# Hand-over of the low-part weight splits and their shared ready count between the Pool and Vector engines, around the attention phase

A Trainium2 kernel in raw Bass, reviewed for correctness before it was run.

## The reference

~~~python
import jax, jax.numpy as jnp
from jax import lax
import numpy as np
D_MODEL = 1024
BATCH = 1
SEQ = 512
DEPTH = 2
RMS_EPS = 1e-6
NEG_INF = -1e30
Q_BLOCK = 128
GLA_HEADS = 4
GLA_DK = 64
GLA_DV = 128
GLA_GATE_RANK = 16
GLA_TAU = 16.0
GLA_CHUNK = 64
DSA_HEADS = 4
DSA_HEAD_DIM = 64
IDX_HEADS = 8
IDX_DIM = 32
DSA_TOPK = 256
MLA_HEADS = 4
MLA_Q_RANK = 192
MLA_KV_RANK = 128
MLA_NOPE_DIM = 64
MLA_ROPE_DIM = 32
MLA_V_DIM = 64
MLA_QK_DIM = MLA_NOPE_DIM + MLA_ROPE_DIM
ROPE_THETA = 10000.0
D_FF = 4 * D_MODEL
GLA_WIDTH = GLA_HEADS * GLA_DV
DSA_WIDTH = DSA_HEADS * DSA_HEAD_DIM
MLA_WIDTH = MLA_HEADS * MLA_V_DIM
D_MIX = GLA_WIDTH + DSA_WIDTH + MLA_WIDTH
IN_SPLITS = (
    GLA_HEADS * GLA_DK,
    GLA_HEADS * GLA_DK,
    GLA_WIDTH,
    GLA_WIDTH,
    GLA_GATE_RANK,
    DSA_WIDTH,
    DSA_WIDTH,
    DSA_WIDTH,
    IDX_HEADS * IDX_DIM,
    IDX_DIM,
    IDX_HEADS,
    MLA_Q_RANK,
    MLA_KV_RANK,
    MLA_ROPE_DIM,
)
D_IN = sum(IN_SPLITS)
kernel_name = "hybrid_gla_dsa_mla_parallel_heads"
def rms_norm(x, gain):
    xf = x.astype(jnp.float32)
    y = xf * lax.rsqrt(jnp.mean(xf * xf, axis=-1, keepdims=True) + RMS_EPS)
    return (y * gain.astype(jnp.float32)).astype(x.dtype)
def rotary(x, pos):
    half = x.shape[-1] // 2
    inv_freq = ROPE_THETA ** (-jnp.arange(half, dtype=jnp.float32) / half)
    ang = pos.astype(jnp.float32)[:, None] * inv_freq[None, :]
    cos = jnp.cos(ang)[None, :, None, :]
    sin = jnp.sin(ang)[None, :, None, :]
    xf = x.astype(jnp.float32)
    x1, x2 = xf[..., :half], xf[..., half:]
    return jnp.concatenate([x1 * cos - x2 * sin, x2 * cos + x1 * sin], axis=-1).astype(x.dtype)
def split_columns(proj):
    outs, start = [], 0
    for width in IN_SPLITS:
        outs.append(proj[..., start:start + width])
        start += width
    return outs
def gla_chunked(q, k, v, log_a):
    B, S, H, DK = q.shape
    DV = v.shape[-1]
    C = GLA_CHUNK
    N = S // C
    def chunks(t):
        return t.astype(jnp.float32).reshape(B, N, C, H, t.shape[-1]).transpose(0, 1, 3, 2, 4)
    qc = chunks(q) * (DK ** -0.5)
    kc, vc, gc = chunks(k), chunks(v), chunks(log_a)
    b = jnp.cumsum(gc, axis=3)
    b_end = b[:, :, :, -1:, :]
    q_dec = qc * jnp.exp(b)
    k_inv = kc * jnp.exp(-b)
    causal = jnp.tril(jnp.ones((C, C), dtype=bool))
    scores = jnp.where(causal, jnp.einsum('bnhcd,bnhsd->bnhcs', q_dec, k_inv), 0.0)
    o_intra = jnp.einsum('bnhcs,bnhsv->bnhcv', scores, vc)
    k_end = kc * jnp.exp(b_end - b)
    state_inc = jnp.einsum('bnhcd,bnhcv->bnhdv', k_end, vc)
    chunk_decay = jnp.exp(b_end[:, :, :, 0, :])
    def step(state, inp):
        dec, inc = inp
        return dec[..., None] * state + inc, state
    init = jnp.zeros((B, H, DK, DV), jnp.float32)
    _, s_prev = lax.scan(step, init, (jnp.moveaxis(chunk_decay, 1, 0), jnp.moveaxis(state_inc, 1, 0)))
    s_prev = jnp.moveaxis(s_prev, 0, 1)
    o = o_intra + jnp.einsum('bnhcd,bnhdv->bnhcv', q_dec, s_prev)
    return o.transpose(0, 1, 3, 2, 4).reshape(B, S, H, DV)
def to_blocks(t, nb):
    return jnp.moveaxis(t.reshape((t.shape[0], nb, Q_BLOCK) + t.shape[2:]), 1, 0)
def dsa_attention(q, k, v, iq, ik, iw):
    B, S, H, Dh = q.shape
    L = k.shape[1]
    top_k = min(DSA_TOPK, L // 4)
    nb = S // Q_BLOCK
    key_pos = jnp.arange(L)
    starts = jnp.arange(nb) * Q_BLOCK
    gather = jax.vmap(lambda table, idx: table[idx])
    scale = Dh ** -0.5
    def one_block(args):
        qb, iqb, iwb, t0 = args
        q_pos = t0 + jnp.arange(Q_BLOCK)
        rel = jax.nn.relu(jnp.einsum('bqhd,bsd->bqhs', iqb, ik))
        score = jnp.einsum('bqhs,bqh->bqs', rel, iwb).astype(jnp.float32)
        visible = key_pos[None, :] <= q_pos[:, None]
        score = jnp.where(visible[None], score, NEG_INF)
        _, idx = lax.top_k(score, top_k)
        valid = idx <= q_pos[None, :, None]
        k_sel = gather(k, idx)
        v_sel = gather(v, idx)
        logits = jnp.einsum('bqhd,bqkhd->bqhk', qb, k_sel).astype(jnp.float32) * scale
        logits = jnp.where(valid[:, :, None, :], logits, NEG_INF)
        p = jax.nn.softmax(logits, axis=-1).astype(v.dtype)
        return jnp.einsum('bqhk,bqkhd->bqhd', p, v_sel)
    out = lax.map(one_block, (to_blocks(q, nb), to_blocks(iq, nb), to_blocks(iw, nb), starts))
    return jnp.moveaxis(out, 0, 1).reshape(B, S, H, Dh)
def causal_block_attention(q, k, v):
    B, S, H, Dq = q.shape
    Dv = v.shape[-1]
    L = k.shape[1]
    nb = S // Q_BLOCK
    key_pos = jnp.arange(L)
    starts = jnp.arange(nb) * Q_BLOCK
    scale = Dq ** -0.5
    def one_block(args):
        qb, t0 = args
        q_pos = t0 + jnp.arange(Q_BLOCK)
        logits = jnp.einsum('bqhd,bshd->bhqs', qb, k).astype(jnp.float32) * scale
        visible = key_pos[None, :] <= q_pos[:, None]
        logits = jnp.where(visible[None, None], logits, NEG_INF)
        p = jax.nn.softmax(logits, axis=-1).astype(v.dtype)
        return jnp.einsum('bhqs,bshd->bqhd', p, v)
    out = lax.map(one_block, (to_blocks(q, nb), starts))
    return jnp.moveaxis(out, 0, 1).reshape(B, S, H, Dv)
def token_mix(h, pos, w_in, gla_gate_up, gla_gate_bias, gla_out_norm,
              dsa_q_norm, dsa_k_norm, dsa_out_norm,
              mla_q_latent_norm, mla_kv_latent_norm, mla_w_uq, mla_w_ukv,
              mla_q_norm, mla_k_norm, mla_out_norm, w_out):
    B, S, _ = h.shape
    proj = h @ w_in
    (g_q, g_k, g_v, g_gate, g_lr, d_q, d_k, d_v,
     i_q, i_k, i_w, m_cq, m_ckv, m_kr) = split_columns(proj)
    def heads(t, n):
        return t.reshape(B, S, n, t.shape[-1] // n)
    log_a = jax.nn.log_sigmoid((g_lr @ gla_gate_up + gla_gate_bias).astype(jnp.float32)) / GLA_TAU
    o_gla = gla_chunked(heads(g_q, GLA_HEADS), heads(g_k, GLA_HEADS),
                        heads(g_v, GLA_HEADS), heads(log_a, GLA_HEADS)).astype(h.dtype)
    o_gla = rms_norm(o_gla, gla_out_norm).reshape(B, S, GLA_WIDTH) * jax.nn.silu(g_gate)
    q_d = rms_norm(heads(d_q, DSA_HEADS), dsa_q_norm)
    k_d = rms_norm(heads(d_k, DSA_HEADS), dsa_k_norm)
    v_d = heads(d_v, DSA_HEADS)
    idx_w = i_w * ((IDX_HEADS * IDX_DIM) ** -0.5)
    o_dsa = dsa_attention(q_d, k_d, v_d, heads(i_q, IDX_HEADS), i_k, idx_w)
    o_dsa = rms_norm(o_dsa, dsa_out_norm).reshape(B, S, DSA_WIDTH)
    q_m = heads(rms_norm(m_cq, mla_q_latent_norm) @ mla_w_uq, MLA_HEADS)
    kv_m = heads(rms_norm(m_ckv, mla_kv_latent_norm) @ mla_w_ukv, MLA_HEADS)
    k_nope, v_m = kv_m[..., :MLA_NOPE_DIM], kv_m[..., MLA_NOPE_DIM:]
    k_rope = jnp.broadcast_to(m_kr[:, :, None, :], (B, S, MLA_HEADS, MLA_ROPE_DIM))
    q_m = rms_norm(q_m, mla_q_norm)
    k_m = rms_norm(jnp.concatenate([k_nope, k_rope], axis=-1), mla_k_norm)
    q_m = jnp.concatenate([q_m[..., :MLA_NOPE_DIM], rotary(q_m[..., MLA_NOPE_DIM:], pos)], axis=-1)
    k_m = jnp.concatenate([k_m[..., :MLA_NOPE_DIM], rotary(k_m[..., MLA_NOPE_DIM:], pos)], axis=-1)
    o_mla = causal_block_attention(q_m, k_m, v_m)
    o_mla = rms_norm(o_mla, mla_out_norm).reshape(B, S, MLA_WIDTH)
    return jnp.concatenate([o_gla, o_dsa, o_mla], axis=-1) @ w_out
def squared_relu_mlp(h, w_up, w_down):
    return jnp.square(jax.nn.relu(h @ w_up)) @ w_down
def setup_inputs(seed: int = 0) -> dict:
    key = jax.random.key(seed)
    ks = jax.random.split(key, 24)
    f32 = jnp.float32
    def dense(k, shape, fan_in, scale=1.0):
        return jax.random.normal(k, shape, f32) * (scale * fan_in ** -0.5)
    def gain(k, shape):
        return 1.0 + 0.02 * jax.random.normal(k, shape, f32)
    res_scale = (2 * DEPTH) ** -0.5
    return {
        "x": jax.random.normal(ks[0], (BATCH, SEQ, D_MODEL), f32),
        "attn_norm": gain(ks[1], (DEPTH, D_MODEL)),
        "w_in": dense(ks[2], (DEPTH, D_MODEL, D_IN), D_MODEL),
        "gla_gate_up": dense(ks[3], (DEPTH, GLA_GATE_RANK, GLA_HEADS * GLA_DK), GLA_GATE_RANK),
        "gla_gate_bias": 0.1 * jax.random.normal(ks[4], (DEPTH, GLA_HEADS * GLA_DK), f32),
        "gla_out_norm": gain(ks[5], (DEPTH, GLA_HEADS, GLA_DV)),
        "dsa_q_norm": gain(ks[6], (DEPTH, DSA_HEAD_DIM)),
        "dsa_k_norm": gain(ks[7], (DEPTH, DSA_HEAD_DIM)),
        "dsa_out_norm": gain(ks[8], (DEPTH, DSA_HEADS, DSA_HEAD_DIM)),
        "mla_q_latent_norm": gain(ks[9], (DEPTH, MLA_Q_RANK)),
        "mla_kv_latent_norm": gain(ks[10], (DEPTH, MLA_KV_RANK)),
        "mla_w_uq": dense(ks[11], (DEPTH, MLA_Q_RANK, MLA_HEADS * MLA_QK_DIM), MLA_Q_RANK),
        "mla_w_ukv": dense(ks[12], (DEPTH, MLA_KV_RANK, MLA_HEADS * (MLA_NOPE_DIM + MLA_V_DIM)), MLA_KV_RANK),
        "mla_q_norm": gain(ks[13], (DEPTH, MLA_QK_DIM)),
        "mla_k_norm": gain(ks[14], (DEPTH, MLA_QK_DIM)),
        "mla_out_norm": gain(ks[15], (DEPTH, MLA_HEADS, MLA_V_DIM)),
        "w_out": dense(ks[16], (DEPTH, D_MIX, D_MODEL), D_MIX, res_scale),
        "mlp_norm": gain(ks[17], (DEPTH, D_MODEL)),
        "w_up": dense(ks[18], (DEPTH, D_MODEL, D_FF), D_MODEL),
        "w_down": dense(ks[19], (DEPTH, D_FF, D_MODEL), D_FF, res_scale),
    }
def reference(x, attn_norm, w_in, gla_gate_up, gla_gate_bias, gla_out_norm,
              dsa_q_norm, dsa_k_norm, dsa_out_norm,
              mla_q_latent_norm, mla_kv_latent_norm, mla_w_uq, mla_w_ukv,
              mla_q_norm, mla_k_norm, mla_out_norm, w_out,
              mlp_norm, w_up, w_down):
    pos = jnp.arange(x.shape[1], dtype=jnp.int32)
    for l in range(DEPTH):
        h = rms_norm(x, attn_norm[l])
        x = x + token_mix(h, pos, w_in[l], gla_gate_up[l], gla_gate_bias[l], gla_out_norm[l],
                          dsa_q_norm[l], dsa_k_norm[l], dsa_out_norm[l],
                          mla_q_latent_norm[l], mla_kv_latent_norm[l], mla_w_uq[l], mla_w_ukv[l],
                          mla_q_norm[l], mla_k_norm[l], mla_out_norm[l], w_out[l])
        h = rms_norm(x, mlp_norm[l])
        x = x + squared_relu_mlp(h, w_up[l], w_down[l])
    return x
_drawn_inputs = setup_inputs
def setup_inputs(seed=0):
    import zlib
    import numpy as np
    out = dict(_drawn_inputs(seed))
    spreads = {}
    factors = {'gla_gate_bias': 3.843,
     'gla_out_norm': 6.698,
     'dsa_q_norm': 6.673,
     'dsa_k_norm': 6.726,
     'dsa_out_norm': 6.32,
     'mla_q_latent_norm': 7.266,
     'mla_kv_latent_norm': 4.711,
     'mla_q_norm': 6.879,
     'mla_k_norm': 7.346,
     'mla_out_norm': 5.911,
     'mlp_norm': 3.119}
    for name, (base, spread) in spreads.items():
        noise = np.random.default_rng([zlib.crc32(name.encode()), seed]).standard_normal(out[name].shape)
        drawn = base * np.exp(spread * noise) if base else spread * noise
        out[name] = __import__('jax').numpy.asarray(drawn.astype(out[name].dtype))
    for name, factor in factors.items():
        out[name] = (out[name] * factor).astype(out[name].dtype)
    return out
~~~

## The kernel before

This version failed with a semaphore race:

~~~text
SemaphoreRace: DVE (I-6406) increments semaphore 134:lo_ready from 27 to 28 and is not ordered after SP (I-8355)'s wait for it >= 27, which can be met by Pool (I-210) (incremented it to 27) and also by this update: on hardware the wait may pass after either.
~~~

Parts that the change does not touch are left out, as marked.

~~~python
from contextlib import ExitStack
import numpy as np
import concourse.bass as bass
from concourse import mybir
F32 = mybir.dt.float32
F32R = mybir.dt.float32r
ALU = mybir.AluOpType
ACT = mybir.ActivationFunctionType
P = 128
T = 512
D = 1024
KB = D // P
TB = T // P
DEPTH = 2
D_FF = 4096
EPS = 1e-6
NEG = -1e30
TAKEN = -3e38
GLA_H, GLA_DK, GLA_DV, RANK, TAU, CHUNK = 4, 64, 128, 16, 16.0, 64
H, DH = 4, 64
IDX_H, IDX_D = 8, 32
MIXED = [0, 1, 6, 7, 2, 3, 4, 5]
MIX_OF = [("gla", 0), ("gla", 1), ("out", 0), ("out", 1), ("gla", 2), ("gla", 3), ("out", 2), ("out", 3), ("out", 4)]
TOPK = min(256, T // 4)
SEL_AT = {1: 0, 2: 2 * P, 3: 5 * P, 4: 9 * P}
Q_RANK, KV_RANK, NOPE, ROPE = 192, 128, 64, 32
QK = NOPE + ROPE
NCHUNK = T // CHUNK
_WIDTHS = [256, 256, 512, 512, RANK, 256, 256, 256, IDX_H * IDX_D, IDX_D, IDX_H, Q_RANK, KV_RANK, ROPE]
_C = np.concatenate([[0], np.cumsum(_WIDTHS)]).tolist()
GQ, GK, GV, GG, GLR, DQ, DK, DV, IQ, IK, IW, CQ, CKV, KR, D_IN = _C
UNITS = ["iq0", "iq1", "small", "dv", "dv", "dv", "cq", "ckv", "dq0", "dq1", "dk0", "dk1",
         "gq0", "gq1", "gk0", "gk1", "gg0", "gg1", "gg2", "gg3", "gv", "gv", "gv", "gv"]
N_IN = len(UNITS)
N_OUT = KB
GROUPS = D_FF // (8 * P)
N_MLP = GROUPS * 16
N_UNIT = N_IN + N_OUT + N_MLP
AHEAD = 2
WARM = 16
POOL_LOW = range(6, N_IN - 1)
DVW = H * DH + IDX_H + RANK
DV_BLOCKS = [(0, 3), (3, 6), (6, 8)]
G_ATTN, G_MLP, G_BIAS, G_GLA, G_DQ, G_DK, G_DSA, G_QLAT, G_KVLAT, G_MQ, G_MK, G_MLA, G_MKN = (
    0, 8, 16, 18, 22, 23, 24, 26, 28, 29, 30, 31, 33)
W_GATE = 40
W_UQ = W_GATE + 256
W_UK = W_UQ + 2 * H * P
W_UV = W_UK + H * NOPE
N_PAR = W_UV + H * DH
C_ID = 0
C_BLK = C_ID + P
C_ROT = C_BLK + P
C_EPS = C_ROT + ROPE
C_GM = C_EPS + 1
C_CAUSAL = C_GM + P
C_SCAN = C_CAUSAL + T
C_COS = C_SCAN + T
N_CONST = C_COS + T
class Sem:
    def __init__(self, ctx, nc, name, per, start=0):
        self.sem = ctx.enter_context(nc.semaphore(name))
        self.per, self.start = per, start
    def at(self, layer, k):
        return self.sem, layer * self.per + (self.start + k + 1)
N_ATT = 2 * H * TB
LEAD, LAG, PLANES = 3, 2, 4
PAIR = 2 * TB
SCORE_SLOT = {2: 1}
OUT_SLOT = {1: 0, 6: 1}
STAT_SLOT = {j + 2 + half: 2 * pr + half for j, pr in OUT_SLOT.items() for half in range(2)}
CHOSEN_SLOT = {2: 1, 4: 2, 5: 3}
GATE_SLOT = {6: 0, 7: 1, 27: 2, 28: 3}
N_MLA = H * TB
TURNING = [f"lg{j}" for j in range(LEAD)]
for _j in range(N_MLA):
    TURNING += [f"lg{_j + LEAD}"] if _j + LEAD < N_MLA else []
    TURNING += [f"gs{2 * SCORE_SLOT[_j] + i}" for i in range(2)] if _j in SCORE_SLOT else []
    TURNING += [f"gst{STAT_SLOT[_j]}"] if _j in STAT_SLOT else []
PAIR_LEAD = 4
TAIL = []
for _j in range(N_MLA - PAIR_LEAD, N_ATT):
    if _j % 2 == 0 and _j + PAIR_LEAD < N_ATT:
        TAIL += [(f"lg{i}", (3, 7, 2, 6)[i % 4]) for i in (_j + PAIR_LEAD, _j + PAIR_LEAD + 1)]
    if _j % PAIR == LAG + 3:
        TAIL += [(f"aost{_j // PAIR - 1}", 6)]
TAIL += [("aost3", 7), ("aost4", 3)]
LATE, SOON = slice(0, P), slice(P, T)
def part_of(j):
    pr, r = divmod(j % N_MLA, 2 * TB)
    qb, hp = divmod(r, 2)
    return pr, (TB - 1 - qb if j >= N_ATT - PAIR else qb), hp
USES = (
# ... lines 94 to 112 left out
NO_FILL = ("ao0", "ao1", "ao2", "ao3", "ao4")
class Banks:
    def __init__(self, ctx, nc):
# ... lines 116 to 120 left out
        self.t = [ctx.enter_context(nc.psum_tensor(f"bank{b}", [P, T], F32)) for b in range(8)]
        self.fill = [ctx.enter_context(nc.semaphore(f"bank{b}_filled")) for b in range(8)]
        self.free = [ctx.enter_context(nc.semaphore(f"bank{b}_freed")) for b in range(8)]
# ... lines 124 to 138 left out
NORMS = (["cqst", "ckvst", "dqst0", "mqst0", "dqst1", "mqst1", "dkst0", "mqst2", "dkst1", "mqst3"]
         + ["mkst0", "mkst1"] + [f"gst{h}" for h in range(GLA_H)]
         + [f"aost{b}" for b in range(5)])
N_NORM = len(NORMS)
VEC_LINKS = 400
ACT_LINKS = 2
def build_trunk(nc, x_in, stream, params, consts, out):
    with ExitStack() as ctx:
        base = nc.sbuf_base if isinstance(nc.sbuf_base, int) else nc.sbuf_base()
        slab = ctx.enter_context(nc.sbuf_tensor("slab", [P, 207 * 256], F32))
# ... lines 149 to 161 left out
        xgl, xl0 = place("xgl", [P, KB, T], F32R)
        raw, _ = place("raw", [P, 2, 1024])
        wh, _ = place("wh", [P, 2, 1024], F32R)
        wl, _ = place("wl", [P, 2, 1024], F32R)
        gqp, g0 = place("gqp", [P, GLA_H, T])
        kinv, _ = place("kinv", [P, 2, T])
# ... lines 168 to 195 left out
        lnb, _ = place("lnb", [P, T])
        rsb, _ = place("rsb", [P, 2, T])
        tf, _ = place("tf", [P, 2, T])
        rb, _ = place("rb", [P, T])
        glrs, _ = place("glrs", [P, T], at=pb0 + 2048)
        con, _ = place("con", [P, N_CONST])
        par, par0 = place("par", [P, N_PAR])
        pb2, _ = place("pb2", [P, 2, T], at=par0 + 4 * W_UQ)
        pt2, _ = place("pt2", [P, T], at=xh0 + 4 * MIXED[-1] * T)
        pt3, _ = place("pt3", [P, T], at=xl0 + 4 * MIXED[-1] * T)
        ones, _ = place("ones", [P, P])
        low_rows, _ = place("low_rows", [P, P])
        turn_rows, _ = place("turn_rows", [P, P])
        rcol, _ = place("rcol", [P, TB])
        rinv, _ = place("rinv", [P, N_ATT])
        iws, _ = place("iws", [P, 3, IDX_H])
        m8, _ = place("m8", [P, 3, 8])
        nb, _ = place("nb", [P, N_ATT])
        rsum, _ = place("rsum", [P, N_ATT])
        ident = con[:, C_ID:C_ID + P]
        cos = con[64:QK, C_COS:C_COS + T]
        sin = con[QK:P, C_COS:C_COS + T]
        blk = con[:, C_BLK:C_BLK + P]
        eps = con[:, C_EPS:C_EPS + 1]
        def causal(qb):
            return con[:, C_CAUSAL + (TB - 1 - qb) * P:C_CAUSAL + T]
        def probs(j, n=T):
            i = j % PLANES
            return pb[:, i, 0:n] if i < 2 else pb2[:, i - 2, 0:n]
        def probs_t(j, n=T):
            return (ptb[:, 0, 0:n], ptb[:, 1, 0:n], pt2[:, 0:n], pt3[:, 0:n])[j % PLANES]
        def opening_square(k):
            return (sqb, tf, rsb, e1)[k // 2][:, k % 2]
        def gain(c, lo=0, hi=P):
            return par[lo:hi, c:c + 1]
        B = Banks(ctx, nc)
        def S(name, per=1, start=0):
            return Sem(ctx, nc, name, per, start)
        x_loaded = [ctx.enter_context(nc.semaphore(f"x_loaded{d}")) for d in range(KB)]
        half_loaded = ctx.enter_context(nc.semaphore("half_loaded"))
        const_loaded = ctx.enter_context(nc.semaphore("const_loaded"))
        gains_loaded = ctx.enter_context(nc.semaphore("gains_loaded"))
        par_loaded = ctx.enter_context(nc.semaphore("par_loaded"))
        raw_loaded = [ctx.enter_context(nc.semaphore(f"raw_loaded{i}")) for i in range(2)]
        out_stored = ctx.enter_context(nc.semaphore("out_stored"))
        half_high = S("half_high", 0)
        half_low = S("half_low", 0)
        hi_ready = S("hi_ready", N_UNIT)
        lo_ready = S("lo_ready", N_UNIT, start=2)
        token_spent = S("token_spent", 5)
        x_ready = S("x_ready", 8 * GROUPS, start=8)
        xh_ready = S("xh_ready", 2 * KB)
        xl_ready = S("xl_ready", 2 * KB, start=1)
        sq_ready = S("sq_ready", 2 * KB)
        sq_summed = S("sq_summed", 2 * KB)
        rb_ready = S("rb_ready", 2)
        last_added = ctx.enter_context(nc.semaphore("last_added"))
        ones_ready = S("ones_ready", 0)
        rows_ready = S("rows_ready", 0)
        padded = S("padded", 2)
        zeroed = S("zeroed", 3)
        ik_ready = S("ik_ready", 4)
        kr_ready = S("kr_ready")
        rel_used = S("rel_used", 3 * IDX_H)
        gate_ready = S("gate_ready", 2)
        decay_ready = S("decay_ready", 2)
        exp_ready = S("exp_ready", 2)
        nsq_ready = S("nsq_ready", N_NORM)
        nrs_ready = S("nrs_ready", N_NORM, start=1)
        nrs_used = S("nrs_used", N_NORM, start=2)
        krsq_ready = S("krsq_ready")
        krg_ready = S("krg_ready")
        q_copied = S("q_copied", H)
        krb_ready = S("krb_ready")
        kend_ready = S("kend_ready", 2)
        gg_ready = S("gg_ready", GLA_H)
        p_ready = S("p_ready", 2 * H * TB)
        pn_ready = S("pn_ready", 2 * H * TB)
        weighed = S("weighed", 2 * H * TB, start=2)
        mixf_ready = S("mixf_ready", KB + 1)
        mixh_ready = S("mixh_ready", KB + 1)
        mix_ready = S("mix_ready", KB + 1)
        up_filled = [S(f"up_filled{b}", GROUPS * 4) for b in range(2)]
        up_freed = [S(f"up_freed{b}", GROUPS * 4, start=1) for b in range(2)]
        dn_filled = [S(f"down_filled{b}", GROUPS * 4) for b in range(2)]
        dn_freed = [S(f"down_freed{b}", GROUPS * 4, start=1) for b in range(2)]
        hh_ready = S("hh_ready", GROUPS * 8)
        hid_ready = S("hid_ready", GROUPS * 8)
        hl_ready = S("hl_ready", GROUPS * 8, start=2)
        vec_chain = S("vec_chain", VEC_LINKS)
        act_chain = S("act_chain", ACT_LINKS)
        block = ctx.enter_context(nc.Block())
        def unit_done(l, u):
            if u >= N_IN:
                return B.filled(l, f"out{u - N_IN}")
            if UNITS[u] == "dv":
                return B.filled(l, "dv3") if u == 5 else token_spent.at(l, u - 3)
            if UNITS[u] == "gv":
                return B.filled(l, "gv3") if u == 23 else token_spent.at(l, u - 20 + 2)
            return B.filled(l, UNITS[u])
        passed = ctx.enter_context(nc.semaphore("passed"))
        def alone(eng):
            eng.sem_inc(passed, 1)
        def by_chunk(bank):
            return bank.rearrange("p (c h q) -> p c h q", c=4, h=2)
        def norm_index(name):
            return NORMS.index(name)
        REL = [(qb, h) for qb in (3, 2, 1) for h in range(IDX_H)]
        def scores_of(qb):
            return sel[:, SEL_AT[qb]:SEL_AT[qb + 1]]
        @block.sync
        def _(sp):
            sp.dma_start(raw[:, 0, 0:T], stream[0][:, 0:T]).then_inc(half_loaded, 16)
            sp.dma_start(raw[:, 0, T:2 * T], stream[0][:, T:2 * T]).then_inc(raw_loaded[0], 16)
            for d in (2, 4, 6, 7):
                sp.dma_start(x[:, d], x_in[:, d]).then_inc(x_loaded[d], 16)
            sp.dma_start(raw[:, 1], stream[1]).then_inc(raw_loaded[1], 16)
            with sp.Fori(1, DEPTH * N_UNIT // 2) as i:
                for s in range(2):
                    sp.wait_ge(lo_ready.sem, 2 * i + (s + 1))
                    sp.dma_start(raw[:, s], stream[2 * i + s]).then_inc(raw_loaded[s], 16)
            for d in range(KB):
                if d == KB - 1:
                    sp.wait_ge(last_added, 1)
                else:
                    sp.wait_ge(*x_ready.at(DEPTH, d - KB))
                sp.dma_start(out[:, d], x[:, d]).then_inc(out_stored, 16)
            sp.wait_ge(out_stored, 16 * KB)
        @block.gpsimd
        def _(pool):
            pool.memset(ones[:], 1.0).then_inc(ones_ready.sem, 1)
            def sum_square(l, half, k):
                e = half * KB + k
                pool.wait_ge(*sq_ready.at(l, e))
                if k == 0:
                    alone(pool)
                    op = pool.tensor_copy(lnb[:], sqb[:, k % 2])
                else:
                    pool.wait_ge(*sq_summed.at(l, e - 1))
                    op = pool.tensor_tensor(lnb[:], lnb[:], sqb[:, k % 2], ALU.add)
                op.then_inc(sq_summed.sem, 1)
            pool.wait_ge(x_loaded[5], 16)
            pool.wait_ge(x_loaded[7], 16)
            pool.dma_start(con[:], consts).then_inc(const_loaded, 16)
            pool.dma_start(par[:, W_GATE:N_PAR], params[0][:, W_GATE:N_PAR]).then_inc(par_loaded, 16)
            for l in range(DEPTH):
                pool.wait_ge(*x_ready.at(l, -1))
                alone(pool)
                pool.memset(glrs[:], 0.0).then_inc(padded.sem, 1)
                pool.wait_ge(*padded.at(l, 0))
                alone(pool)
                pool.memset(cqn[QK:P, 1], 0.0).then_inc(padded.sem, 1)
                pool.wait_ge(*padded.at(l, 1))
                alone(pool)
                pool.memset(gqp[:], 0.0).then_inc(zeroed.sem, 1)
                pool.wait_ge(*lo_ready.at(l, POOL_LOW[0] + AHEAD - 1))
                for u in POOL_LOW:
                    pool.wait_ge(*hi_ready.at(l, u + AHEAD))
                    pool.tensor_tensor(wl[:, u % 2], raw[:, u % 2], wh[:, u % 2], ALU.subtract)\
                        .then_inc(lo_ready.sem, 1)
                    if u == 19:
                        pool.wait_ge(*B.filled(l, "mv1"))
                        alone(pool)
                    if u in (19, 21):
                        pool.memset(ke[:, (u - 19) // 2], 0.0).then_inc(zeroed.sem, 1)
                for k in range(KB):
                    sum_square(l, 1, k)
                final = l == DEPTH - 1
                if not final:
                    pool.wait_ge(*xl_ready.at(l, 2 * KB - 1))
                    pool.dma_start(par[:], params[l + 1]).then_inc(par_loaded, 16)
                def add_share(g, d):
                    pool.wait_ge(dn_freed[d % 2].sem, l * 16 + g * 4 + (d // 2 + 2))
                    pool.tensor_tensor(x[:, d], x[:, d], rsb[:, d % 2], ALU.add).then_inc(x_ready.sem, 1)
                with pool.Fori(0, GROUPS - 1) as g:
                    for d in range(KB):
                        add_share(g, d)
                for d in range(KB - final):
                    add_share(GROUPS - 1, d)
                    if d >= 1 and not final:
                        sum_square(l + 1, 0, d - 1)
                if not final:
                    sum_square(l + 1, 0, KB - 1)
        @block.tensor
        def _(pe):
            def weights_ready(l, u):
                pe.wait_ge(*lo_ready.at(l, u))
            def n_block(k):
                return slice(k * P, (k + 1) * P)
            def feature_unit(l, u, name, act_h, act_l, order=range(KB), before=None):
                s = u % 2
                if (l, u) != (0, 0):
                    weights_ready(l, u)
                pe.wait_ge(*B.vacant(l, name))
                bank = B[name]
                order = list(order)
                for n, k in enumerate(order):
                    if before is not None:
                        before(k)
                    wk_h, wk_l = wh[:, s, n_block(k)], wl[:, s, n_block(k)]
                    last = n == len(order) - 1
                    pe.matmul(bank[:], wk_l, act_h[:, k], start=(n == 0), stop=False)
                    pe.matmul(bank[:], wk_h, act_h[:, k], start=False, stop=False)
                    m = pe.matmul(bank[:], wk_h, act_l[:, k], start=False, stop=last)
                m.then_inc(*B.on_fill(name))
            def token_units(l, u0, blocks, width, stem, between=None):
                for i, (ka, kb) in enumerate(blocks):
# ... lines 403 to 405 left out
                    for tb in range(TB):
# ... lines 407 to 409 left out
                        for k in range(ka, kb):
                            c = (k - ka) * width
                            r_h, r_l = wh[:, s, c:c + width], wl[:, s, c:c + width]
                            a_h = xgh[:, k, tb * P:(tb + 1) * P]
                            a_l = xgl[:, k, tb * P:(tb + 1) * P]
# ... lines 415 to 435 left out
            for l in range(DEPTH):
# ... lines 437 to 662 left out
                FIRST_OUT = {N_ATT - 1: (0, 3), N_ATT: (3, 5)}
                def first_out(d, n0, n1):
                    s, name = (N_IN + d) % 2, f"out{d}"
                    if n0 == 0:
                        weights_ready(l, N_IN + d)
                        pe.wait_ge(*B.vacant(l, name))
                    for n in range(n0, n1):
                        k = MIXED[n]
                        pe.wait_ge(*mix_ready.at(l, n if n < KB - 1 else KB))
                        wk_h, wk_l = wh[:, s, n_block(k)], wl[:, s, n_block(k)]
                        pe.matmul(B[name][:], wk_l, xgh[:, k], start=(n == 0), stop=False)
                        pe.matmul(B[name][:], wk_h, xgh[:, k], start=False, stop=False)
# ... lines 675 to 724 left out
                for d in range(2, KB):
                    feature_unit(l, N_IN + d, f"out{d}", xgh, xgl, order=MIXED)
                def mlp_unit(s, waits, src_h, src_l, filled, before=None):
                    for w in waits:
                        pe.wait_ge(*w)
                    for k in range(KB):
                        if before is not None:
                            before(k)
                        pe.matmul(B.t[s][:], wl[:, s, n_block(k)], src_h[:, k], start=(k == 0), stop=False)
                        pe.matmul(B.t[s][:], wh[:, s, n_block(k)], src_h[:, k], start=False, stop=False)
                        m = pe.matmul(B.t[s][:], wh[:, s, n_block(k)], src_l[:, k], start=False, stop=(k == KB - 1))
                    m.then_inc(filled.sem, 1)
                def up_group(g, before=None):
                    with pe.Fori(0, 4) as p:
                        for s in range(2):
                            mlp_unit(s, [(lo_ready.sem, l * N_UNIT + g * 16 + p * 2 + (N_IN + N_OUT + s + 3)),
                                         (up_freed[s].sem, l * 16 + g * 4 + p + 1),
                                         (dn_freed[s].sem, l * 16 + g * 4 + 1)],
                                     xmh, xml, up_filled[s], before if s == 0 else None)
                def down_group(g):
# ... lines 745 to 749 left out
                    with pe.Fori(0, 4) as p:
                        for s in range(2):
                            mlp_unit(s, [(lo_ready.sem, l * N_UNIT + g * 16 + p * 2 + (N_IN + N_OUT + 8 + s + 3)),
                                         (up_freed[s].sem, l * 16 + g * 4 + 5),
                                         (dn_freed[s].sem, l * 16 + g * 4 + p + 1)],
# ... lines 755 to 769 left out
        def _(act):
# ... lines 771 to 774 left out
            def split(s, loads):
                act.wait_ge(raw_loaded[s], 16 * loads)
                act.activation(wh[:, s], raw[:, s], ACT.Copy).then_inc(hi_ready.sem, 1)
            act.preload_act_table_set("natural_log_exp_and_others")
            def gained_high(k, dst, g):
# ... lines 780 to 790 left out
            act.wait_ge(half_loaded, 16)
            act.activation(wh[:, 0, 0:T], raw[:, 0, 0:T], ACT.Copy).then_inc(half_high.sem, 1)
            act.wait_ge(gains_loaded, 16)
            for k in range(KB):
                if k == 1:
                    act.wait_ge(raw_loaded[0], 16)
                    act.activation(wh[:, 0, T:2 * T], raw[:, 0, T:2 * T], ACT.Copy).then_inc(hi_ready.sem, 1)
                act.wait_ge(x_loaded[k], 16)
                gained_high(k, xgh, G_ATTN)
# ... lines 800 to 805 left out
            for l in range(DEPTH):
# ... lines 807 to 811 left out
                def next_unit(u):
                    act.wait_ge(*unit_done(l, u))
                    split(u % 2, l * (N_UNIT // 2) + ((u + AHEAD) // 2 + 1))
                def square(name, src, rows=slice(0, P), wait=None):
                    if wait is not None:
# ... lines 817 to 855 left out
                def tasks(u):
# ... lines 857 to 955 left out
                    if u == 22:
                        for tb in range(TB):
                            act.wait_ge(*B.filled(l, f"gv{tb}"))
                            act.activation(gvt[:, tb], B[f"gv{tb}"][:], ACT.Copy, scale=rcol[:, tb:tb + 1])\
                                .then_inc(*B.on_read(f"gv{tb}"))
                for u in range(N_IN):
                    if (l, u) != (0, 0):
                        next_unit(u)
# ... lines 964 to 1015 left out
                for d in range(KB):
                    next_unit(N_IN + d)
                    act.wait_ge(*B.freed(l, f"out{d}"))
                    gained(l, 1, d, xmh, G_MLP)
# ... lines 1020 to 1036 left out
                if not final:
                    act.wait_ge(par_loaded, 16 * l + 32)
                for d in range(KB - AHEAD if final else KB):
                    p, s = divmod(d, 2)
                    act.wait_ge(dn_filled[s].sem, l * 16 + (GROUPS - 1) * 4 + p + 1)
# ... lines 1042 to 1046 left out
        def _(vec):
            for sem in (lo_ready, xl_ready, nrs_ready, nrs_used, weighed, hl_ready, *up_freed, *dn_freed):
                vec.sem_inc(sem.sem, sem.start)
            for freed in B.free:
                vec.sem_inc(freed, 1)
            vec.memset(low_rows[0:64], 1.0).then_inc(rows_ready.sem, 1)
            vec.memset(low_rows[64:P], 0.0).then_inc(rows_ready.sem, 1)
            vec.memset(turn_rows[0:64], 0.0).then_inc(rows_ready.sem, 1)
            vec.memset(turn_rows[64:QK], 1.0).then_inc(rows_ready.sem, 1)
            vec.memset(turn_rows[QK:P], 0.0).then_inc(rows_ready.sem, 1)
            def low_part(s, hi_wait):
                vec.wait_ge(*hi_wait)
                vec.tensor_tensor(wl[:, s], raw[:, s], wh[:, s], ALU.subtract).then_inc(lo_ready.sem, 1)
            def low_half(part, hi_wait, done):
                vec.wait_ge(*hi_wait)
                vec.tensor_tensor(wl[:, 0, part], raw[:, 0, part], wh[:, 0, part], ALU.subtract).then_inc(done.sem, 1)
            low_half(slice(0, T), half_high.at(0, 0), half_low)
            vec.sem_inc(x_ready.sem, x_ready.start)
            def gained_low(l, half, k, dst_h, dst_l, g):
                vec.wait_ge(*xh_ready.at(l, half * KB + k))
                vec.scalar_tensor_tensor(dst_l[:, k], x[:, k], gain(g + k), dst_h[:, k],
                                         ALU.mult, ALU.subtract).then_inc(xl_ready.sem, 1)
            vec.wait_ge(gains_loaded, 16)
            def sum_square(k):
# ... lines 1071 to 1077 left out
            for k in range(KB):
                if k == 1:
                    low_half(slice(T, 2 * T), hi_ready.at(0, 0), lo_ready)
                vec.wait_ge(x_loaded[k], 16)
                gained_low(0, 0, k, xgh, xgl, G_ATTN)
            low_part(1, hi_ready.at(0, 1))
            for k in range(4):
                sum_square(k)
            low_part(0, hi_ready.at(0, 2))
            for k in range(4, KB):
                sum_square(k)
            for l in range(DEPTH):
# ... lines 1090 to 1220 left out
                def tasks(u):
# ... lines 1222 to 1226 left out
                    if u == 7:
                        weighted(3)
                        for pr in range(2):
                            vec.wait_ge(*gate_ready.at(l, pr))
                            link(vec.scalar_tensor_tensor(e1[:, pr], tf[:, pr], 0.0, e2[:, pr],
                                                          ALU.min, ALU.subtract))
                            vec.tensor_tensor_scan(tf[:, pr], con[:, C_SCAN:C_SCAN + T], e1[:, pr], 0.0,
                                                   ALU.mult, ALU.add).then_inc(decay_ready.sem, 1)
# ... lines 1235 to 1279 left out
                done = 0
                for u in range(N_IN):
                    if u not in POOL_LOW and (l, u) != (0, 0):
                        low_part(u % 2, hi_ready.at(l, u + AHEAD))
                    evacuations(u)
                    select_steps(done, per_slot.get(u, 0))
# ... lines 1286 to 1303 left out
                def mix_half(i):
                    f = use_factor(f"gst{i}")
                    vec.tensor_tensor(normed(i)[:, i % 2], B[f"go{i}"][:], f, ALU.mult).then_inc(*B.on_read(f"go{i}"))
                    vec.wait_ge(*B.freed(l, f"go{i}"))
                    vec.sem_inc(nrs_used.sem, 1)
                def gate(h):
                    vec.wait_ge(*gg_ready.at(l, h))
# ... lines 1311 to 1314 left out
                def mix(j, name, bank, g):
# ... lines 1316 to 1318 left out
                    vec.wait_ge(*B.freed(l, bank))
                    vec.sem_inc(mixf_ready.sem, 1)
                    vec.sem_inc(nrs_used.sem, 1)
                def mix_low(kind, i, cols=slice(0, T)):
                    n = MIX_OF.index((kind, i))
                    k = MIXED[min(n, KB - 1)]
                    vec.wait_ge(*mixh_ready.at(l, n))
                    src = gated if kind == "gla" else tf
                    vec.tensor_tensor(xgl[:, k, cols], src[:, i % 2, cols], xgh[:, k, cols], ALU.subtract)\
                        .then_inc(mix_ready.sem, 1)
                def mix_last(j, name, bank, cols):
# ... lines 1330 to 1332 left out
                    vec.wait_ge(*B.freed(l, bank))
                    vec.sem_inc(mixf_ready.sem, 1)
                    vec.sem_inc(nrs_used.sem, 1)
                def mask_max(j):
                    qb = part_of(j)[1]
# ... lines 1338 to 1341 left out
                    if j >= PLANES:
                        vec.wait_ge(*B.filled(l, f"pt{j - PLANES}"))
                    alone(vec)
                    vec.tensor_tensor_reduce(probs(j, n), B[f"lg{j}"][:, 0:n], mask, -scale, 3.4e38,
                                             ALU.add, ALU.min, nb[:, j:j + 1]).then_inc(*B.on_read(f"lg{j}"))
                def normalise(j):
                    n = (part_of(j)[1] + 1) * P
                    vec.wait_ge(*p_ready.at(l, j))
                    link(vec.reciprocal(rinv[:, j:j + 1], rsum[:, j:j + 1]))
                    vec.tensor_scalar(probs(j, n), probs(j, n), rinv[:, j:j + 1], None, ALU.mult)\
                        .then_inc(pn_ready.sem, 1)
                def out_mix(b):
                    mix(b, f"aost{b}", f"ao{b}", (G_MLA if b < 2 else G_DSA) + b % 2)
                for j in range(LEAD):
                    mask_max(j)
                def states(pr, half):
                    name = f"inc{pr}{half}"
                    vec.wait_ge(*B.filled(l, name))
                    for c in range(4 * half, min(4 * half + 4, NCHUNK - 1)):
                        inc = B[name][:, (c % 4) * P:(c % 4 + 1) * P]
                        if c == 0:
                            op = vec.tensor_copy(st[:, 1, pr], inc)
                        else:
                            op = vec.scalar_tensor_tensor(st[:, c + 1, pr], st[:, c, pr],
                                                          e1[:, pr, c * CHUNK + CHUNK - 1:c * CHUNK + CHUNK], inc,
                                                          ALU.mult, ALU.add)
                        if c % 4 == 3 or c == NCHUNK - 2:
                            op.then_inc(*B.on_read(name))
                            vec.wait_ge(*B.freed(l, name))
                        else:
                            link(op)
                normalise(0)
                states(0, 0)
                masked_scores(1)
                states(0, 1)
                masked_scores(0)
                for j in range(N_ATT):
                    if j + 1 < N_ATT:
                        normalise(j + 1)
                    if j - 1 in SCORE_SLOT:
                        for h in range(2 * SCORE_SLOT[j - 1], 2 * SCORE_SLOT[j - 1] + 2):
                            masked_scores(h)
                    if j + LEAD < N_ATT:
                        mask_max(j + LEAD)
                    if j < 2:
                        states(1, j)
                    if j in CHOSEN_SLOT:
                        chosen(CHOSEN_SLOT[j])
                    if j == 14:
                        vec.wait_ge(raw_loaded[0], 16 * (l * (N_UNIT // 2) + (N_IN + AHEAD) // 2 + 1))
                        low_part(1, hi_ready.at(l, N_IN + 1))
                    if j - 1 in STAT_SLOT:
                        mix_half(STAT_SLOT[j - 1])
                    if j in GATE_SLOT:
                        gate(GATE_SLOT[j])
                    if j - 2 in GATE_SLOT:
                        mix_low("gla", GATE_SLOT[j - 2])
                    if j % PAIR == LAG + 5 and j > PAIR:
                        out_mix(j // PAIR - 1)
                    if j % PAIR == 1 and j > 2 * PAIR:
                        mix_low("out", j // PAIR - 2)
                mix_low("out", 2)
                mix_last(3, "aost3", "ao3", SOON)
                mix_low("out", 3, SOON)
                mix_last(4, "aost4", "ao4", LATE)
                mix_low("out", 4, LATE)
                for d in range(KB):
                    low_part(d % 2, hi_ready.at(l, N_IN + d + AHEAD))
                    vec.wait_ge(*B.filled(l, f"out{d}"))
                    vec.tensor_tensor(x[:, d], x[:, d], B[f"out{d}"][:], ALU.add).then_inc(*B.on_read(f"out{d}"))
                    gained_low(l, 1, d, xmh, xml, G_MLP)
                def hidden_group(g):
                    with vec.Fori(0, 4) as p:
                        for s in range(2):
                            vec.wait_ge(hh_ready.sem, l * 32 + g * 8 + p * 2 + (s + 1))
                            vec.tensor_tensor(sqb[:, s], tf[:, s], tf[:, s], ALU.mult).then_inc(hid_ready.sem, 1)
                            vec.wait_ge(hid_ready.sem, l * 32 + g * 8 + p * 2 + (s + 1))
                            vec.tensor_tensor(hl[:, p * 2 + s], sqb[:, s], hh[:, p * 2 + s], ALU.subtract)\
                                .then_inc(hl_ready.sem, 1)
                            low_part(s, (hi_ready.sem, l * N_UNIT + g * 16 + p * 2 + (N_IN + N_OUT + AHEAD + 1 + s)))
                def share(g, p, s, lows=True):
                    vec.wait_ge(dn_filled[s].sem, l * 16 + g * 4 + p + 1)
                    vec.wait_ge(x_ready.sem, l * 32 + g * 8 + p * 2 + (7 + s))
                    vec.tensor_tensor(rsb[:, s], B.t[s][:], rb[:], ALU.mult).then_inc(dn_freed[s].sem, 1)
                    if lows:
                        low_part(s, (hi_ready.sem, l * N_UNIT + g * 16 + p * 2 + (N_IN + N_OUT + 8 + AHEAD + 1 + s)))
                vec.wait_ge(*sq_summed.at(l, 2 * KB - 1))
                alone(vec)
                hidden_group(0)
                vec.wait_ge(*B.filled(l, "mstat"))
                vec.tensor_scalar(rb[:], B["mstat"][:], 1.0 / D, EPS, ALU.mult, ALU.add).then_inc(*B.on_read("mstat"))
                vec.wait_ge(*B.freed(l, "mstat"))
                vec.reciprocal(rb[:], rb[:]).then_inc(rb_ready.sem, 1)
                vec.wait_ge(*rb_ready.at(l, 1))
                alone(vec)
                with vec.Fori(0, 4) as p:
                    for s in range(2):
                        share(0, p, s)
                with vec.Fori(1, GROUPS - 1) as g:
                    hidden_group(g)
                    with vec.Fori(0, 4) as p:
                        for s in range(2):
                            share(g, p, s)
                hidden_group(GROUPS - 1)
                if l < DEPTH - 1:
                    vec.wait_ge(par_loaded, 16 * l + 32)
                    for d in range(KB):
                        share(GROUPS - 1, d // 2, d % 2)
                        if d >= 1:
                            gained_low(l + 1, 0, d - 1, xgh, xgl, G_ATTN)
                    gained_low(l + 1, 0, KB - 1, xgh, xgl, G_ATTN)
                else:
                    for d in range(KB):
                        share(GROUPS - 1, d // 2, d % 2, lows=d < KB - AHEAD)
                    vec.wait_ge(*dn_freed[1].at(l, GROUPS * 4 - 1))
                    vec.tensor_tensor(x[:, KB - 1], x[:, KB - 1], rsb[:, 1], ALU.add).then_inc(last_added, 1)
                assert links[0] <= VEC_LINKS
                vec.sem_inc(vec_chain.sem, VEC_LINKS - links[0])
def weight_stream(w_in, w_out, w_up, w_down):
    cols = {"iq": IQ, "dq": DQ, "dk": DK, "gq": GQ, "gk": GK, "gg": GG}
    def blocks(w, rows, columns):
        part = w[rows[0]:rows[1]][:, columns]
        return part.reshape(-1, P, part.shape[1]).transpose(1, 0, 2).reshape(P, -1)
    stream = np.zeros((DEPTH * N_UNIT, P, 1024), w_in.dtype)
    for l in range(DEPTH):
        n = l * N_UNIT
        token = 0
        for u, name in enumerate(UNITS):
# ... lines 1470 to 1485 left out
            stream[n + u, :, :part.shape[1]] = part
        n += N_IN
        for d in range(KB):
            stream[n + d] = blocks(w_out[l], (0, D), np.r_[d * P:(d + 1) * P])
# ... lines 1490 to 1544 left out
def kernel(**inputs):
# ... lines 1546 to 1555 left out
    args = [nc.dram_tensor(n, v.shape, F32, kind="ExternalInput").ap() for n, v in arrays.items()]
    out = nc.dram_tensor("out_y", (P, KB, T), F32, kind="ExternalOutput").ap()
# ... lines 1558 to 1562 left out
~~~

## The change

The low half of weight unit 25 in each layer is computed on the Vector engine at attention step 14, while Pool produces the units before it. So that `lo_ready` does not change hands between engines at that point, Vector reports the unit on a new semaphore, `late_low`. Pool waits for that and raises `lo_ready` itself, as the last step of `POOL_LOW`. Vector takes the count back before the output projection, after waiting for the value that covers unit 25.

~~~diff
--- before.py
+++ after.py
@@ -37,9 +37,9 @@
 N_MLP = GROUPS * 16
 N_UNIT = N_IN + N_OUT + N_MLP
 AHEAD = 2
 WARM = 16
-POOL_LOW = range(6, N_IN - 1)
+POOL_LOW = range(6, N_IN)
 DVW = H * DH + IDX_H + RANK
 DV_BLOCKS = [(0, 3), (3, 6), (6, 8)]
 G_ATTN, G_MLP, G_BIAS, G_GLA, G_DQ, G_DK, G_DSA, G_QLAT, G_KVLAT, G_MQ, G_MK, G_MLA, G_MKN = (
     0, 8, 16, 18, 22, 23, 24, 26, 28, 29, 30, 31, 33)
@@ -241,8 +241,9 @@
         half_high = S("half_high", 0)
         half_low = S("half_low", 0)
         hi_ready = S("hi_ready", N_UNIT)
         lo_ready = S("lo_ready", N_UNIT, start=2)
+        late_low = S("late_low")
         token_spent = S("token_spent", 5)
         x_ready = S("x_ready", 8 * GROUPS, start=8)
         xh_ready = S("xh_ready", 2 * KB)
         xl_ready = S("xl_ready", 2 * KB, start=1)
@@ -349,8 +350,12 @@
                 alone(pool)
                 pool.memset(gqp[:], 0.0).then_inc(zeroed.sem, 1)
                 pool.wait_ge(*lo_ready.at(l, POOL_LOW[0] + AHEAD - 1))
                 for u in POOL_LOW:
+                    if u == N_IN - 1:
+                        pool.wait_ge(*late_low.at(l, 0))
+                        pool.sem_inc(lo_ready.sem, 1)
+                        continue
                     pool.wait_ge(*hi_ready.at(l, u + AHEAD))
                     pool.tensor_tensor(wl[:, u % 2], raw[:, u % 2], wh[:, u % 2], ALU.subtract)\
                         .then_inc(lo_ready.sem, 1)
                     if u == 19:
@@ -1387,10 +1392,10 @@
                         states(1, j)
                     if j in CHOSEN_SLOT:
                         chosen(CHOSEN_SLOT[j])
                     if j == 14:
-                        vec.wait_ge(raw_loaded[0], 16 * (l * (N_UNIT // 2) + (N_IN + AHEAD) // 2 + 1))
-                        low_part(1, hi_ready.at(l, N_IN + 1))
+                        vec.wait_ge(*hi_ready.at(l, N_IN + 1))
+                        vec.tensor_tensor(wl[:, 1], raw[:, 1], wh[:, 1], ALU.subtract).then_inc(late_low.sem, 1)
                     if j - 1 in STAT_SLOT:
                         mix_half(STAT_SLOT[j - 1])
                     if j in GATE_SLOT:
                         gate(GATE_SLOT[j])
@@ -1404,8 +1409,9 @@
                 mix_last(3, "aost3", "ao3", SOON)
                 mix_low("out", 3, SOON)
                 mix_last(4, "aost4", "ao4", LATE)
                 mix_low("out", 4, LATE)
+                vec.wait_ge(*lo_ready.at(l, N_IN + AHEAD - 1))
                 for d in range(KB):
                     low_part(d % 2, hi_ready.at(l, N_IN + d + AHEAD))
                     vec.wait_ge(*B.filled(l, f"out{d}"))
                     vec.tensor_tensor(x[:, d], x[:, d], B[f"out{d}"][:], ALU.add).then_inc(*B.on_read(f"out{d}"))
~~~

## The check

The check is the build for the chip, then a run in the instruction-level simulator with its race detector on. The run must end, and the outputs must be finite and agree with the reference within bounds. The ways it can end:

A. it passes
B. a data race: two accesses to the same memory (SBUF, PSUM or DRAM) that nothing orders, a PSUM bank conflict among them
C. a semaphore race: a wait that different increments can meet, or an increment or clear that is not ordered with a wait and can change what the wait sees
D. deadlock or hang: instructions wait on each other for ever, whether the build finds the cycle, the simulator stops, or the run times out
E. NaN or inf turns up in an output or on the way
F. wrong values: finite, but they differ from the reference by more than the check allows
G. a read of memory that was never written or still holds another tile's data, or an access out of bounds
H. the build refuses the kernel: no space, an operand or instruction that the hardware rules do not allow, or a check of the builder such as low-precision accumulation
I. the chip stops the program with an error

## The review, before the run

**Counts on `lo_ready`.** `at(l, k)` is 96·l + k + 3.
- In layer 0, Vector adds the start value 2 and units 0 to 7, which reaches 10. Pool waits for exactly that: `lo_ready.at(l, POOL_LOW[0] + AHEAD - 1)`.
- Pool's steps u = 6..22 cover units 8..24 and reach 27. The new step u = 23 adds one, reaching 28.
- Vector waits for `lo_ready.at(l, N_IN + AHEAD - 1)` = 28, and its d loop starts at 29 with unit 26, as `at(0, 26)` requires.
- Layer 0 ends at unit 97 with value 100. Layer 1 reaches 106 at its own hand-over, then 123 and 124.
- The old text produced unit 25 twice, at u = 23 in the input loop and again at j == 14. Widening `POOL_LOW` removes the first.

**`late_low`.** There is one increment per layer, on Vector, and one wait for l + 1 on Pool. Safe.

**Buffers of slot 1.**
- `wl[:, 1]` is rewritten at j == 14 after `hi_ready.at(l, 25)`. ACT raises that only after `unit_done(l, 23)`, so PE has finished with the old contents.
- The chain Vector, `late_low`, Pool, `lo_ready` orders this write before PE's read for unit 25. It also orders the reads of `raw[:, 1]` before SP's reload at 28. Safe.

**Deadlock.** Pool now blocks until step 14 of attention. Its next work is `sum_square(l, 1, k)`, needed only after the attention steps, and both `ke` memsets are already done at u = 19 and 21. ACT raises `hi_ready` for unit 25 in the input loop, before attention. No cycle was found.

**Hand-over at 28.** Vector's update from 28 to 29 follows a wait for 28, the same form as Pool's accepted hand-over at 10. Safe.

**Shapes, numerics, space.** The subtraction is the same operation on the same tiles. One more semaphore is needed, and `sem_inc` on Pool is already used by `alone`. Safe.

**Least trusted: `pool.sem_inc(lo_ready.sem, 1)` after the u = 22 subtraction.**
- The update to 27 is a `.then_inc` on a Pool `tensor_tensor`, so it fires when that engine instruction completes. The update to 28 is a bare `sem_inc`.
- The Trainium skill's PSUM page says a sequencer-only instruction waits only for earlier instructions to be dispatched, not completed. Program order on Pool therefore does not put 27 before 28.
- The kernel treats `sem_inc` that way elsewhere. `mix_half` waits for its own `B.freed(l, f"go{i}")` before `vec.sem_inc(nrs_used.sem, 1)`.

The remaining question is whether `late_low` orders the two.
- It follows `hi_ready` ≥ 26, which needs `gv3` filled and `raw_loaded[1]` ≥ 16·13.
- That load follows SP's wait for `lo_ready` ≥ 26, which is unit 23 and not unit 24.
- The third `zeroed` increment comes from the memset at u = 21, also before u = 22.
- Value 27 itself is awaited only by SP (i = 13, s = 0) and by PE in `first_out(0, …)`, listed for step 31. Neither visibly feeds Vector by step 14.
- The removed wait on `raw_loaded[0]` ≥ 16·14 did supply this order, because that load follows SP's wait for 27.

So SP's wait for 27 can be met by the u = 22 subtraction or, if that is still in flight, by the `sem_inc`. In the second case SP could reload `raw[:, 0]` while Pool still reads it. This is the earlier report again, with Pool in Vector's place.

**What could save it.** The detector may treat every increment of one engine as ordered. It evidently accepts consecutive Pool `tensor_tensor` increments. Whether it extends that to a sequencer increment is the open question. A wait for `lo_ready.at(l, N_IN)` before the `sem_inc` would close it.

Chances: A 0.34, B 0.04, C 0.51, D 0.04, E 0.01, F 0.03, G 0.01, H 0.01, I 0.01.

Forecast: C.

## The result

The version failed with a semaphore race.

~~~text
SemaphoreRace: Pool (I-212) increments semaphore 134:lo_ready from 27 to 28 and is not ordered after SP (I-8355)'s wait for it >= 27, which can be met by Pool (I-210) (incremented it to 27) and also by this update: on hardware the wait may pass after either.
~~~

## The repair

A later version passed the same check. Against the failing version:

~~~diff
--- before.py
+++ after.py
@@ -236,19 +236,18 @@
         const_loaded = ctx.enter_context(nc.semaphore("const_loaded"))
         gains_loaded = ctx.enter_context(nc.semaphore("gains_loaded"))
         par_loaded = ctx.enter_context(nc.semaphore("par_loaded"))
         raw_loaded = [ctx.enter_context(nc.semaphore(f"raw_loaded{i}")) for i in range(2)]
         out_stored = ctx.enter_context(nc.semaphore("out_stored"))
         half_high = S("half_high", 0)
         half_low = S("half_low", 0)
         hi_ready = S("hi_ready", N_UNIT)
         lo_ready = S("lo_ready", N_UNIT, start=2)
-        late_low = S("late_low")
         token_spent = S("token_spent", 5)
         x_ready = S("x_ready", 8 * GROUPS, start=8)
         xh_ready = S("xh_ready", 2 * KB)
         xl_ready = S("xl_ready", 2 * KB, start=1)
         sq_ready = S("sq_ready", 2 * KB)
         sq_summed = S("sq_summed", 2 * KB)
         rb_ready = S("rb_ready", 2)
         last_added = ctx.enter_context(nc.semaphore("last_added"))
         ones_ready = S("ones_ready", 0)
@@ -345,22 +344,18 @@
                 pool.memset(glrs[:], 0.0).then_inc(padded.sem, 1)
                 pool.wait_ge(*padded.at(l, 0))
                 alone(pool)
                 pool.memset(cqn[QK:P, 1], 0.0).then_inc(padded.sem, 1)
                 pool.wait_ge(*padded.at(l, 1))
                 alone(pool)
                 pool.memset(gqp[:], 0.0).then_inc(zeroed.sem, 1)
                 pool.wait_ge(*lo_ready.at(l, POOL_LOW[0] + AHEAD - 1))
                 for u in POOL_LOW:
-                    if u == N_IN - 1:
-                        pool.wait_ge(*late_low.at(l, 0))
-                        pool.sem_inc(lo_ready.sem, 1)
-                        continue
                     pool.wait_ge(*hi_ready.at(l, u + AHEAD))
                     pool.tensor_tensor(wl[:, u % 2], raw[:, u % 2], wh[:, u % 2], ALU.subtract)\
                         .then_inc(lo_ready.sem, 1)
                     if u == 19:
                         pool.wait_ge(*B.filled(l, "mv1"))
                         alone(pool)
                     if u in (19, 21):
                         pool.memset(ke[:, (u - 19) // 2], 0.0).then_inc(zeroed.sem, 1)
                 for k in range(KB):
@@ -1369,38 +1364,35 @@
                         else:
                             op = vec.scalar_tensor_tensor(st[:, c + 1, pr], st[:, c, pr],
                                                           e1[:, pr, c * CHUNK + CHUNK - 1:c * CHUNK + CHUNK], inc,
                                                           ALU.mult, ALU.add)
                         if c % 4 == 3 or c == NCHUNK - 2:
                             op.then_inc(*B.on_read(name))
                             vec.wait_ge(*B.freed(l, name))
                         else:
                             link(op)
+                states(0, 0)
                 normalise(0)
-                states(0, 0)
                 masked_scores(1)
                 states(0, 1)
                 masked_scores(0)
                 for j in range(N_ATT):
                     if j + 1 < N_ATT:
                         normalise(j + 1)
                     if j - 1 in SCORE_SLOT:
                         for h in range(2 * SCORE_SLOT[j - 1], 2 * SCORE_SLOT[j - 1] + 2):
                             masked_scores(h)
                     if j + LEAD < N_ATT:
                         mask_max(j + LEAD)
                     if j < 2:
                         states(1, j)
                     if j in CHOSEN_SLOT:
                         chosen(CHOSEN_SLOT[j])
-                    if j == 14:
-                        vec.wait_ge(*hi_ready.at(l, N_IN + 1))
-                        vec.tensor_tensor(wl[:, 1], raw[:, 1], wh[:, 1], ALU.subtract).then_inc(late_low.sem, 1)
                     if j - 1 in STAT_SLOT:
                         mix_half(STAT_SLOT[j - 1])
                     if j in GATE_SLOT:
                         gate(GATE_SLOT[j])
                     if j - 2 in GATE_SLOT:
                         mix_low("gla", GATE_SLOT[j - 2])
                     if j % PAIR == LAG + 5 and j > PAIR:
                         out_mix(j // PAIR - 1)
                     if j % PAIR == 1 and j > 2 * PAIR:
~~~

## Which parts matter

Each of these was run through the same check:

- only the part of the repair at lines 354 to 357 (from `if u == N_IN - 1:`) of the failing version: failed with a data race ("RaceCondition: Single-core race (core 0) / READ(raw_52) without proper synchronization with prior op WRITE(raw_52) that updates raw_loaded1 to 224, but this READ only waited on raw_loaded1 >= 208. The prior op is SDMA packets on HWDGE queue of SP (qSPDynamicHW) engines 0,1,2,3,4,5,6,7,8,9,10,11,12,13,14,15 (#32 on engine 0). / Prior Instruction I-136 :  SP DMACopy out=[dt.float32@raw_52_set+1024:[[2048, 128], [1, 1024]], R64[SP_bcreg0_lo:SP_bcreg0_hi]] in=[dt.float32@in_stream_set:R[SP_tmp_134][[1024, 128], [1, 1024]], R64[SP_bcreg0_lo:SP_bcreg0_hi]] que")
- only the part of the repair at lines 1378 to 1379 (from `normalise(0)`) of the failing version: failed with a semaphore race, as before
- only the part of the repair at lines 1395 to 1397 (from `if j == 14:`) of the failing version: deadlocked ("DeadlockException: Deadlock detected! / simulate(): machine quiescent with 5 timeline(s) still parked — deadlock: /   core 0 I-1792: parked on SemWait { wait: SyncWait { sync_type: semaphore, id: 134, ant_name: Some("lo_ready"), wait_mode: sem_ge_imm, wait_value: Some(28), wait_reg: None }, receive_overhead_ns: 12 }")
- the repair without its part at lines 245 to 245 (from `late_low = S("late_low")`) of the failing version: passed the check
- the repair without its part at lines 1378 to 1379 (from `normalise(0)`) of the failing version: passed the check

## Why

**The fault.** The lines are the new last step of Pool's loop:

- `pool.wait_ge(*late_low.at(l, 0))`
- `pool.sem_inc(lo_ready.sem, 1)`

In layer 0 `lo_ready.at(l, k)` is k + 3. Pool's steps u = 6 to 22 cover units 8 to 24. Each raises the count by `.then_inc(lo_ready.sem, 1)` on a `tensor_tensor`, and u = 22 takes it from 26 to 27. The step u = 23 then raises it to 28 with a bare `sem_inc`. These two match I-210 and I-212 in the message.

SP waits for 27 at i = 13, s = 0 of `sp.wait_ge(lo_ready.sem, 2 * i + (s + 1))`. It then loads unit 26 into `raw[:, 0]`, the tile that u = 22 reads. The wait must therefore mean that this subtraction has finished. The increment of an engine instruction fires on its completion. A sequencer instruction, as the Trainium skill's PSUM page states, waits only until earlier ones have been dispatched. Program order on Pool thus does not hold the `sem_inc` behind the u = 22 subtraction, and either update can be the one that brings the count to 27.

`late_low` does not supply the order. Vector raises it after `hi_ready.at(l, N_IN + 1)`, which is 26. That needs the load of unit 25, and SP makes that load after its wait for 26, not 27. The wait on `raw_loaded[0]` that the change removed stood for the load of unit 26, made after SP's wait for 27.

The bare increment is what differs from the accepted steps. Each Pool step raises the count from k + 2 to k + 3 for unit k. In the printed code its `hi_ready` wait reaches back only to SP's wait for k + 1. So those updates are not visibly ordered after SP's wait for k + 2 either, and yet the later version passes. Its step u = 23 also stands behind a wait and also takes 27 to 28, but by `.then_inc` on a `tensor_tensor`.

**The repair.** Two parts work together.

- Lines 354 to 357 go, so u = 23 becomes an ordinary Pool subtraction. Run alone, this no longer gave the semaphore race but a data race on `raw_52`. The old step at j == 14 remained: it waits only for unit 25, whose load brings `raw_loaded1` to 208. Pool's 28 now lets SP load unit 27, which brings it to 224. The printed message does not reach the reader's name, so Vector as the reader is inferred.
- Lines 1395 to 1397 remove that second subtraction. Run alone, this deadlocked. In code order Pool's u = 23 waits for `late_low`, whose only increment stood in Vector's step j == 14 and is now gone. The count stays at 27, and the instruction in the message waits for 28.

This is a cure and does not merely silence the check. Completion of u = 22 gives 27, completion of u = 23 gives 28, and Pool alone raises the count from 10 until Vector's retained wait for 28.

The declaration at line 245 and the swap of `normalise(0)` and `states(0, 0)` have nothing to do with it. The repair passes without either, and the swap alone left the semaphore race as before. The two working parts with both of those omitted together were not run.

**Not settled.** Keeping `late_low` and adding `pool.wait_ge(*lo_ready.at(l, N_IN))` before the `sem_inc` should also order 27 before 28 (not run). The checker's exact rule for two increments by one engine is inferred from what passed and failed.

## On a chip

It could do harm: if the bare increment took the count to 27 while the u = 22 subtraction was still in flight, SP could reload `raw[:, 0]` under it and spoil the low part of unit 24. That rests on the Trainium skill's PSUM page (a sequencer-only increment is no completion signal) and on the code. The wait for Vector's step 14 probably makes the window rare, but no dependency in the printed code closes it, and no chip run is shown.

## The review in hindsight

The forecast was right, and it named the line and the pair of updates that the tool then reported. The deciding step was to compare the kinds of increment: "The update to 27 is a `.then_inc` on a Pool `tensor_tensor`", whereas "The update to 28 is a bare `sem_inc`".

It then followed `late_low` back through `hi_ready` and `raw_loaded[1]` to SP's wait for 26. This showed with numbers that nothing visible tied the u = 22 completion to the new increment. It also saw that the removed wait on `raw_loaded[0]` had reached back to SP's wait for 27.

It left open whether the checker treats every increment of one engine as ordered. The result answers that for this case: it does not extend to this `sem_inc`. The proposed wait for `lo_ready.at(l, N_IN)` remains not run. No real flaw was found in the argument.

## What to carry to other kernels

When a shared count is raised by a bare semaphore increment, do not take program order on the same engine as proof that earlier `.then_inc` updates have landed. Prefer an increment attached to the engine instruction that does the work, and still check that this instruction comes after the earlier updates: the version before had attached the count to a Vector subtraction, and it failed with a semaphore race too. When an order seems to come through another semaphore, follow it back with numbers to the exact value some engine waits for; here it reached 26 where 27 was needed. When a step moves between engines, add it in the new place and remove it from the old one together: each half of this repair alone failed, one with a data race and one with a deadlock.
